# A change to a kernel

A Trainium2 kernel in Tile. Each change is traced through the code before it is run; then its result is given, and at the end why.

## The inputs

From the reference program:

~~~python
D_MODEL = 1024
BATCH = 1
SEQ = 128
DEPTH = 2
DEC_BATCH = 1
DEC_SEQ = 512
PAST_LEN = 128
GRID_W = 64
N_AH_LAYERS = (DEPTH + 1) // 2
N_ML_LAYERS = DEPTH // 2
A_HEADS = 4
A_KV_HEADS = 2
A_GROUP = A_HEADS // A_KV_HEADS
A_HEAD_DIM = 128
A_Q = A_HEADS * A_HEAD_DIM
A_KV = A_KV_HEADS * A_HEAD_DIM
Q_BLOCK = 128
ROPE_THETA = 10000.0
HY_CH = D_MODEL // 2
HY_BANDS = 8
HY_EMB = 1 + 2 * HY_BANDS
HY_W = 64
HY_TARGET = 1e-2
HY_FAST_PCT = 0.3
HY_SLOW_PCT = 1.5
HY_MAX_DECAY = math.log(HY_TARGET) / HY_FAST_PCT
HY_MIN_DECAY = math.log(HY_TARGET) / HY_SLOW_PCT
AH_IN = A_Q + 2 * A_KV + 3 * HY_CH
AH_OUT = A_Q + HY_CH
ML_HEADS = 8
ML_HEAD_DIM = D_MODEL // ML_HEADS
ML_W = ML_HEADS * ML_HEAD_DIM
ML_IN = 4 * ML_W + 4 * ML_HEADS
ML_CHUNK = 64
D_FF = 2816
NORM_EPS = 1e-6
NEG_BIG = -1e30
kernel_name = 'hybrid_diffusion_step'
~~~

The reference program's inputs, by name, type and shape:

~~~text
x_prompt: float32 [1, 128, 1024]
x_sample: float32 [1, 512, 1024]
cache_attn_k: float32 [1, 1, 128, 2, 128]
cache_attn_v: float32 [1, 1, 128, 2, 128]
state_mlstm_C: float32 [1, 1, 2, 8, 128, 128]
state_mlstm_n: float32 [1, 1, 2, 8, 128]
state_mlstm_m: float32 [1, 1, 2, 8]
c: float32 [1, 1024]
c_ctx: float32 [1024]
w_mod: float32 [2, 1024, 6144]
b_mod: float32 [2, 6144]
norm_mix_pre: float32 [2, 1024]
norm_mix_post: float32 [2, 1024]
norm_ffn_pre: float32 [2, 1024]
norm_ffn_post: float32 [2, 1024]
ffn_w_up: float32 [2, 1024, 5632]
ffn_conv_w: float32 [2, 3, 5632]
ffn_conv_b: float32 [2, 5632]
ffn_w_down: float32 [2, 2816, 1024]
ah_w_in: float32 [1, 1024, 2560]
ah_w_out: float32 [1, 1024, 1024]
attn_q_norm: float32 [1, 128]
attn_k_norm: float32 [1, 128]
hy_conv_w: float32 [1, 3, 1536]
hy_conv_b: float32 [1, 1536]
hy_w1: float32 [1, 17, 64]
hy_b1: float32 [1, 64]
hy_w2: float32 [1, 64, 64]
hy_b2: float32 [1, 64]
hy_w3: float32 [1, 64, 1024]
hy_b3: float32 [1, 1024]
hy_sin_freq: float32 [1, 2, 64]
hy_skip: float32 [1, 512]
ml_w_in: float32 [1, 1024, 4128]
ml_b_gates: float32 [1, 32]
ml_conv_w: float32 [1, 3, 2048]
ml_conv_b: float32 [1, 2048]
ml_head_norm: float32 [1, 1024]
ml_w_out: float32 [1, 1024, 1024]
~~~

## The kernel

This version passes the check below. Parts that the changes do not touch are left out, as marked.

~~~python
import math
from contextlib import ExitStack
import numpy as np
import concourse.bass as bass
import concourse.tile as tile
from concourse import mybir
from concourse._compat import with_exitstack
F32 = mybir.dt.float32
FR = mybir.dt.float32r
I32 = mybir.dt.int32
AF = mybir.ActivationFunctionType
ALU = mybir.AluOpType
AX = mybir.AxisListType
P = 128
D = 1024
KT = D // P
LS, LP = 512, 128
T = LS + LP
NTT = T // P
# ... lines 20 to 45 left out
NV = _n
# ... lines 47 to 91 stand in the diff
                self.advance()
# ... lines 93 to 105 stand in the diff
    rp = ctx.enter_context(tc.tile_pool(name="rp", bufs=11))
    pp = ctx.enter_context(tc.tile_pool(name="pp", bufs=45))
# ... lines 108 to 114 stand in the diff
            nc.sync.dma_start(t, src)
# ... lines 116 to 118 left out
    def row(name, dt=F32):
        return rp.tile([P, D], dt, tag="row", name=name)
# ... lines 121 to 145 stand in the diff
    nc.vector.memset(ones, 1.0)
# ... lines 147 to 163 left out
    def mm3(out, lhs, rhs, first=True, last=True):
        for q, (a, b) in enumerate(SPLIT3):
            MM(out, lhs[a], rhs[b], first and q == 0, last and q == 2)
    PARTS = ((0, CUT, P), (CUT, T, 512))
# ... lines 168 to 173 stand in the diff
                yield
    def fm_task(src, act, name, evac, needs=()):
        def run(w):
            od.need(needs)
            od.take("mm")
            ps = mm(name)
# ... lines 180 to 186 stand in the diff
        def early(n):
            def run(w):
                od.need(needs_a)
                od.take("mm")
                st[n] = (mm(specs[n][1]), w)
                yield from fm_part(st[n][0], w, act, 0)
            return Task(run, specs[n][0], hold=True)
        def late(n):
            def run(_):
                od.need(needs_b)
# ... lines 197 to 203 stand in the diff
    def tm_tasks(lhs, src, nk, tiles, name, finish, prep=None, needs=lambda k: ()):
        pss = {}
        def make(k):
            def run(w):
                od.need(needs(k))
                for i in tiles:
                    if k == 0:
# ... lines 211 to 216 stand in the diff
                            MM(pss[i][:, s], a[x], w[y][:, s], k == 0 and q == 0, k == nk - 1 and q == 2)
                    if k == nk - 1:
                        finish(pss[i], i)
                    yield
            return Task(run, src(k), prep=None if prep is None else (lambda: prep(k)))
# ... lines 222 to 239 left out
    def mod_gate(l, s, r):
        for g in range(2):
            t = row(f"gw{l}{s}{g}")
            for n in range(2):
                c = slice(n * 512, n * 512 + 512)
                yield "aux"
# ... lines 246 to 253 stand in the diff
        if s in (2, 5):
# ... lines 255 to 268 stand in the diff
            MM(pt[:, 2 * k : 2 * k + 2], r[0:5, k * P : (k + 1) * P], V("comb", 0, 2, 0, 5))
        m = const([P, KT, 2], f"mod_{l}{s}")
        pt3 = pt[:, 0:16].rearrange("p (k s) -> p k s", s=2)
        if s in (1, 4):
            g = V(("g_mix" if s == 1 else "g_ffn") + str(l), 0, 8).unsqueeze(2)
# ... lines 274 to 280 stand in the diff
        st = {}
        def make(n, k):
            def run(w):
# ... lines 284 to 289 stand in the diff
                           k == 0 and j == 0 and q == 0, k == 3 and j == 1 and q == 1)
                if k == 3:
                    if n == 0:
# ... lines 293 to 299 stand in the diff
            src = A["w_mod"][l, k * 256 : (k + 1) * 256, s * D + n * 512 : s * D + n * 512 + 512]
            return Task(run, src.rearrange("(j p) c -> p j c", p=P))
        return [make(n, k) for n in range(2) for k in range(4)]
    def new_act(name):
        return [(page(f"{name}h{k}", FR), page(f"{name}l{k}", FR)) for k in range(KT)]
    def pre_norm(x, i, l, s, act, name, key):
        g = 0 if i < 4 else 1
# ... lines 307 to 316 stand in the diff
            yield "aux"
            ps = aux(f"{name}t{b}")
            for q in range(4):
                k = 4 * b + q
                TR(ps[:, q * P : (q + 1) * P], sq[:, k * P : (k + 1) * P])
            sh, gs = mods[l, s], mods[l, s + 1]
            for q in range(4):
                k = 4 * b + q
                t = ps[:, q * P : (q + 1) * P]
                nc.vector.tensor_scalar(t, t, gs[:, k, g : g + 1], sh[:, k, g : g + 1], op0=ALU.mult, op1=ALU.add)
# ... lines 327 to 334 stand in the diff
        t = row(name + "t")
        ss = small(name + "ss", 1)
        nc.scalar.activation(t, ps, AF.Square, accum_out=ss)
# ... lines 338 to 353 stand in the diff
# ... lines 354 to 359 left out
        nc.vector.tensor_scalar(x, ps, V(bname, 0, 1, 0, HW), V(fname, 0, 1, 0, HW), op0=ALU.add, op1=ALU.mult)
# ... lines 361 to 372 left out
    def forward(ft, src_c, src_s, cols, C, S, name):
        n = cols.stop - cols.start
        for comp, src, dst in ((0, src_c, C), (1, src_s, S)):
# ... lines 376 to 385 left out
            if comp == 0:
# ... lines 387 to 394 stand in the diff
        for n, (fn, bn) in enumerate((("hf0", "hb1"), ("hf1", "hb2"))):
            yield "mm"
            ps = mm(f"hyp{n}")
# ... lines 398 to 408 stand in the diff
        for b in range(5):
# ... lines 410 to 417 left out
# ... lines 418 to 429 stand in the diff
            gc, gs = row(f"gc{ft}"), row(f"gs{ft}")
            yield from forward(ft, hs, hd, c, gc, gs, f"g{ft}")
            G.append((gc, gs))
        gp = row("gp")
        yield "mm"
        ps = mm("gpp")
# ... lines 436 to 442 stand in the diff
    def gated_value(i, z1, zv):
        vx[i] = page(f"vx{i}")
        nc.vector.tensor_tensor(vx[i][:, 0:T], z1[:, 0:T], zv[:, 0:T], op=ALU.mult)
# ... lines 446 to 459 stand in the diff
# ... lines 460 to 463 left out
    def inverse(i, ab, yp):
        ch = slice(i * P, (i + 1) * P)
        cl = (i % 2) * P
        ps = mm(f"iy{i}")
# ... lines 468 to 476 left out
        nc.vector.scalar_tensor_tensor(ys, ys, V("hskip", i), ps[:, 0:LS].rearrange("p (a t) -> p t a", a=2),
# ... lines 478 to 484 stand in the diff
        G, gp = hy["G"], hy["gp"]
        yield "mm"
        ps = mm("vpp")
        for q in range(2):
# ... lines 489 to 502 stand in the diff
            ab = [page(f"ab{hf}{q}")[:, 0:512] for q in range(4)]
            for ft in range(2):
# ... lines 505 to 518 left out
# ... lines 519 to 537 stand in the diff
    def attn_setup():
        at["rope"] = page("rope")[:, 0:512].rearrange("p (i a b) -> p i a b", i=4, a=2)
        nc.sync.dma_start(at["rope"], A["rope"])
        at["qkg"] = row("qkg")[:, 0:768].rearrange("p (a b) -> p a b", a=6)
# ... lines 542 to 551 left out
    def qkv_evac(ps, i):
        nc.scalar.copy(at["v"][i], ps[:, 768:1024])
        six = lambda x: x.rearrange("p (a b) -> p a b", a=6)
        sq = row(f"qsq{i}")
        n3 = six(sq[:, 0:768])
        nc.scalar.activation(sq[:, 0:768], ps[:, 0:768], AF.Square)
# ... lines 558 to 560 left out
# ... lines 561 to 573 stand in the diff
# ... lines 574 to 579 left out
# ... lines 580 to 589 stand in the diff
            pt = aux(f"qkt{i}{g}")
            for a in range(3):
                TR(pt[:, a * P : (a + 1) * P], o3[:, 3 * g + a, :])
            for a in range(3):
# ... lines 594 to 601 stand in the diff
        h, nm = 2 * kv + a, f"{2 * kv + a}{i}"
        tk = slice(i * P, (i + 1) * P)
        nk = 5 if i < 4 else 1
        ps = mm(f"s{nm}")
        q = [x[:, tk] for x in at["qT"][h]]
        if i < 4:
            mm3(ps[:, 0:512], q, [x[:, 0:LS] for x in at["kT"][kv]])
            mm3(ps[:, 512:640], q, [x[:, kv, :] for x in at["kc"]])
        else:
            mm3(ps[:, 0:P], q, [x[:, LS:T] for x in at["kT"][kv]])
        s = ps[:, 0 : nk * P]
        mx, su, rr = small(f"mx{nm}", 1), small(f"su{nm}", 1), small(f"rr{nm}", 1)
        nc.vector.tensor_reduce(mx, s, axis=AX.X, op=ALU.max)
# ... lines 615 to 628 stand in the diff
            pt = mm(f"pt{kv}{i}{a}")
            for b in range(nk):
# ... lines 631 to 637 stand in the diff
            h, tk = 2 * kv + a, slice(i * P, (i + 1) * P)
            po = aux(f"po{kv}{i}{a}")
            for b in range(nk):
                v = at["v"][(b if b < 4 else 5) if i < 4 else 4]
                MM(po[:, 0:P], v[:, kv * P : (kv + 1) * P], pth[u][:, b * P : (b + 1) * P], b == 0, b == nk - 1)
            del pth[u]
# ... lines 644 to 671 stand in the diff
# ... lines 672 to 678 left out
    def act_keys(tag, l, tiles):
        return [(tag, l, i) for i in tiles]
    def up_specs(l, act, hid):
        specs = []
        st = {}
        def gate(j):
            def f(ps):
                g = conv(ps, f"fw{l}", f"fb{l}", j, 2 * NJ, f"zg{l}{j}")
                nc.scalar.activation(g[:, 0:T], g[:, 0:T], AF.Gelu)
                st[j] = g
            return f
        def value(j):
            def f(ps):
                v = conv(ps, f"fw{l}", f"fb{l}", NJ + j, 2 * NJ, f"zu{l}{j}")
                hid[j] = page(f"hid{l}{j}")
                nc.gpsimd.tensor_tensor(hid[j][:, 0:T], st.pop(j)[:, 0:T], v[:, 0:T], op=ALU.mult)
# ... lines 695 to 730 left out
        def __init__(self, name):
            self.name, self.t = name, None
# ... lines 733 to 742 left out
    def gates(pg):
# ... lines 744 to 750 stand in the diff
# ... lines 751 to 757 left out
# ... lines 758 to 764 stand in the diff
            nc.vector.tensor_tensor_scan(d(b_[rows]), d(cm[rows]), d(lf[rows]), 0.0, ALU.mult, ALU.add)
            nc.vector.tensor_tensor_scan(d(m_[rows, 0:LS]), d(lf[rows, 0:LS]), d(gi[rows, 0:LS]),
# ... lines 767 to 773 stand in the diff
# ... lines 774 to 779 left out
# ... lines 780 to 786 stand in the diff
        nc.scalar.activation(ws, ws, AF.Exp)
# ... lines 788 to 794 stand in the diff
# ... lines 795 to 797 left out
        sel = cst.tile([104, R], FR, tag="sel", name="sel")
        nc.scalar.copy(sel, V("idst", 0, 40, 0, 104))
        wsd = page("wsd")[:R, 0:80].rearrange("p (d h c) -> p d h c", d=2, h=8)
# ... lines 801 to 807 stand in the diff
            ps = aux(f"colp{cc[0]}")
            for c in cc:
                for q, src in enumerate((aa, wi, em, wt)):
                    o = (c - cc[0]) * 160 + q * R
# ... lines 812 to 825 stand in the diff
    hp = {}
    def head_specs(h):
        def silu2(m, key, name):
            def f(ps):
                z = conv(ps, "mw", "mb", m, 16, "z" + name)
                th = page("t" + name)
                nc.scalar.activation(th[:, 0:T], z[:, 0:T], AF.Tanh, scale=0.5)
                nc.vector.scalar_tensor_tensor(z[:, 0:T], th[:, 0:T], 1.0, z[:, 0:T], op0=ALU.add, op1=ALU.mult)
                hp[h, key] = z
# ... lines 835 to 839 left out
        def ogate(ps):
# ... lines 841 to 847 stand in the diff
                (A["w_ml"][24 + h], f"mo{h}", ogate)]
    def head_mix(h):
# ... lines 850 to 853 left out
        ps = mm(f"vT{h}")
        for c in range(5):
# ... lines 856 to 864 stand in the diff
            TR(ps[:, c * P : (c + 1) * P], k[:, c * P : (c + 1) * P])
        kw = []
        for d in range(2):
            t = page(f"kw{h}{d}")
# ... lines 869 to 876 stand in the diff
            s = slice(c * P, (c + 1) * P)
# ... lines 878 to 885 stand in the diff
            yield "mm"
            mb = mm(f"mb{h}{d}")
            lhs = bc(sel[:, g : g + 1], [104, P])
            MM(mb[:, 0:LS], lhs, mhl[:, 0:LS])
            MM(mb[:, LS:T], lhs, mhl[:, LS:T])
            w = page(f"w{h}{d}")
            for c in range(5):
# ... lines 893 to 903 stand in the diff
            seq = list(range(4)) if d == 0 else [3, 2, 1, 0]
            cb = page(f"cb{nm}")[:, 0:516].rearrange("p (c e) -> p c e", c=4)
            nc.sync.dma_start(cb[:, seq[0], :], A["C0"][d, h])
            yield "aux"
            pd = aux(f"dl{nm}")
            for n in range(3):
                c = seq[n]
                MM(pd[:, n * 129 : n * 129 + 129], kw[d][:, c * P : (c + 1) * P], v1[:, c, :])
            for n in range(3):
# ... lines 913 to 919 stand in the diff
            MM(pc[:, P : P + 1], kw[d][:, LS:T], v1[:, 4, P : P + 1])
            co = page(f"co{nm}")
# ... lines 922 to 929 stand in the diff
            t4 = ps.rearrange("p (c e) -> p c e", c=4)
            for c in range(4):
# ... lines 932 to 939 stand in the diff
            for c in range(4):
                MM(i4[:, c, 0:129], w[:, c * P : (c + 1) * P], v1[:, c, :])
            yield "aux"
            pin = aux(f"pi{nm}")
# ... lines 944 to 951 stand in the diff
            nc.vector.tensor_tensor(dn, dn, col[:, :, 2, g], op=ALU.max)
            nc.vector.reciprocal(dn, dn)
            if d == 0:
                nc.vector.tensor_tensor(c5(hs[:, 0:T]), nu[:, :, 0:P], bc(dn.unsqueeze(2), [P, 5, P]), op=ALU.mult)
# ... lines 956 to 962 stand in the diff
        for c in range(5):
# ... lines 964 to 979 stand in the diff
    tasks = []
    act0 = Lazy("a0")
    tasks += mod_tasks(0, 0) + mod_tasks(0, 1)
    zz = {}
    def u_spec(m):
        def f(ps):
            z = conv(ps, "hw", "hb", m, 12, f"zh{m}")
            zz[m] = z
# ... lines 988 to 994 stand in the diff
    def hyena_rest():
        yield [("vt", i) for i in range(4)]
        yield from long_conv()
# ... lines 998 to 1002 left out
    for half in ((0, 1), (2, 3), (4,)):
        qs.append(tm_tasks(lambda k, i: [x[:, i * P : (i + 1) * P] for x in act0[k]],
                           lambda k: A["w_in0"][k * P : (k + 1) * P, 0:D], KT, half, f"qkv{half[0]}",
                           lambda ps, i: od.spawn(qkv_evac(ps, i))))
    def begin_attn(_):
        od.need([("mix", i) for i in range(4, 8)])
# ... lines 1009 to 1015 stand in the diff
    tasks += [Task(spawn_attn)] + md[12:]
    xs = [None] * NTT
# ... lines 1018 to 1047 left out
    def issue(n):
        while state["dma"] < min(n, len(wt_tasks)):
            t = wt_tasks[state["dma"]]
            t.raw = wp.tile([P, 1024], F32, tag="raw", name=f"wr{state['dma']}")
            three = len(t.src.shape) == 3
            nc.sync.dma_start(t.raw.rearrange("p (j c) -> p j c", j=2) if three else t.raw, t.src)
            state["dma"] += 1
# ... lines 1055 to 1077 left out
    nc.sync.dma_start(hy["w3"][: HW + 1, :], A["hy_w3"])
# ... lines 1079 to 1085 stand in the diff
        nc.sync.dma_start(hy["dfp"][:, 0:256], A["dft_p"])
        yield
    def prologue_x():
# ... lines 1089 to 1098 stand in the diff
        prefetch()
        for _ in t.run(t.w):
            od.pump()
        if t.src is not None and not t.hold:
# ... lines 1103 to 1143 left out
    row = np.repeat(np.arange(LS // 64), 64).astype(np.float32)
# ... lines 1145 to 1253 left out
~~~

## The check

Each version is built for the chip and then run in the instruction-level simulator with its race detector on. The run must end, and the outputs must be finite and agree with the reference within bounds. A version can fail by a data race, a semaphore race, a deadlock, NaN or inf, wrong values, a read of memory that it has not written, or a refusal by the build. The simulator fills memory that was never written with NaN and refuses most reads of bytes that still belong to an earlier tile. Tile gives a tile its slot at its first write; tiles of one tag take their slots in the order in which the code first writes them, while other ready work may be reordered; a deadlock over slots is found when the kernel is built.

## Change 1, to the kernel above

~~~diff
--- before.py
+++ after.py
@@ -47,45 +47,99 @@
 def bc(ap, shape):
     return ap.broadcast_to(list(shape))
 class Order:
+    LAT = 60.0
     def __init__(self):
-        self.clock = 0.0
+        self.t = dict.fromkeys(("PE", "DVE", "ACT", "POOL", "SP"), 0.0)
+        self.wrote = {}
+        self.last = {}
         self.sides = []
         self.ready = set()
         self.cap = {"mm": 3, "aux": 2}
-        self.side_cap = dict(self.cap)
-        self.live = {"mm": 0, "aux": 0}
-    def spawn(self, gen, delay=0.0):
-        self.sides.append([self.clock + delay, gen, ()])
-    def free(self, s):
-        if isinstance(s[2], str):
-            return self.live[s[2]] < self.side_cap[s[2]]
-        return all(k in self.ready for k in s[2])
-    def take(self, kind):
-        while self.live[kind] >= self.cap[kind]:
-            self.advance()
+        self.slots = {k: [0.0] * n for k, n in self.cap.items()}
+        self.fin = 0.0
+    @property
+    def clock(self):
+        return self.t["PE"]
+    @staticmethod
+    def blocks(ap):
+        d = ap.ap
+        pitch = d[0][0] or 1
+        lo = hi = ap.offset % pitch if pitch > 1 else 0
+        for st, n in d[1:]:
+            if st > 0:
+                hi += st * (n - 1)
+            else:
+                lo += st * (n - 1)
+        return ap.name, range(lo // P, hi // P + 1)
+    def avail(self, aps):
+        t = 0.0
+        for ap in aps:
+            nm, bl = self.blocks(ap)
+            w = self.wrote.get(nm)
+            if w:
+                t = max([t] + [w[q] for q in bl if q in w])
+        return t
+    def issue(self, eng, cost, outs, ins, lat=0.0):
+        t = max(self.t[eng], self.avail(ins) + self.LAT)
+        for o in outs:
+            t = max(t, self.last.get(o.name, (0.0, ""))[0] if self.last.get(o.name, (0.0, ""))[1] != eng else 0.0)
+        e = t + cost
+        self.t[eng] = e
+        f = e + lat
+        for o in outs:
+            nm, bl = self.blocks(o)
+            w = self.wrote.setdefault(nm, {})
+            for q in bl:
+                w[q] = f
+        for o in list(outs) + list(ins):
+            x = self.last.get(o.name)
+            if x is None or x[0] < f:
+                self.last[o.name] = (f, eng)
+        self.fin = max(self.fin, f)
+    def spawn(self, gen, after=()):
+        self.sides.append([max(self.clock, self.avail(after)), gen, ()])
+    def when(self, s):
+        r = s[2]
+        if isinstance(r, str):
+            return max(s[0], min(self.slots[r])) if self.slots[r] else None
+        return s[0] if all(k in self.ready for k in r) else None
     def step(self, s):
+        keep, self.fin = self.fin, 0.0
         s[2] = ()
         try:
             d = next(s[1])
         except StopIteration:
             self.sides = [x for x in self.sides if x is not s]
+            self.fin = keep
             return
+        s[0] = max(self.fin, s[0])
         if isinstance(d, (list, str)):
             s[2] = d
-        else:
-            s[0] = self.clock + (d or 0.0)
+        elif d is not None:
+            s[0] = self.clock + d
+        self.fin = keep
     def pump(self):
         while True:
-            due = [s for s in self.sides if s[0] <= self.clock and self.free(s)]
-            if not due:
+            for s in self.sides:
+                w = self.when(s)
+                if w is not None and w <= self.clock:
+                    self.step(s)
+                    break
+            else:
                 return
-            self.step(due[0])
+    def first(self):
+        return min(((w, n) for n, w in enumerate(map(self.when, self.sides)) if w is not None), default=(None, 0))
     def advance(self):
-        ok = [x for x in self.sides if self.free(x)]
-        assert ok, (self.live, [(x[1].__name__, x[2]) for x in self.sides])
-        s = min(ok, key=lambda x: x[0])
-        self.clock = max(self.clock, s[0])
-        self.step(s)
+        w, n = self.first()
+        assert w is not None, [(x[1].__name__, x[2]) for x in self.sides]
+        self.step(self.sides[n])
+    def until(self, t):
+        self.pump()
+        while True:
+            w, n = self.first()
+            if w is None or w >= max(t, self.clock):
+                return
+            self.step(self.sides[n])
     def need(self, keys):
         for k in keys:
             while k not in self.ready:
@@ -93,13 +147,74 @@
     def drain(self):
         while self.sides:
             self.advance()
+    def take(self, kind):
+        while not self.slots[kind]:
+            self.advance()
+        self.until(min(self.slots[kind]))
+    def got(self, kind, ap):
+        assert self.slots[kind], ap.name
+        t = min(self.slots[kind])
+        self.slots[kind].remove(t)
+        self.last[ap.name] = (t, "")
+    def gave(self, kind, ap):
+        self.slots[kind].append(self.last[ap.name][0])
+class Lane:
+    def __init__(self, od, engine, key):
+        self.od, self.engine, self.key = od, engine, key
+    def cost(self, op, outs, ins):
+        n = 1
+        for d in max(outs + ins, key=lambda a: a.free_size()).shape[1:]:
+            n *= d
+        psum = any(str(a.space) == bass.MemoryType.PSUM for a in outs + ins)
+        if self.key == "DVE":
+            if op in ("tensor_scalar", "tensor_copy") and not psum:
+                return 0.52 * n + 70 + (60 if len(ins) > 1 else 0)
+            return 1.04 * n + (130 if psum else 70)
+        if self.key == "ACT":
+            return 0.833 * n + 95 + (145 if len(ins) > 1 else 0)
+        if op == "tensor_tensor":
+            return 2.3 * n + 25
+        return 1.05 * n + 25
+    def __getattr__(self, op):
+        f = getattr(self.engine, op)
+        def call(*args, **kw):
+            r = f(*args, **kw)
+            isap = lambda a: hasattr(a, "free_size")
+            aps = [a for a in args if isap(a)]
+            ins = aps[1:] + [a for k, a in kw.items() if isap(a) and k != "accum_out"]
+            outs = aps[:1] + [a for k, a in kw.items() if k == "accum_out"]
+            if op == "dma_start":
+                t = self.od.t
+                n = outs[0].nbytes()
+                self.od.issue("SP", 70.0, [], [])
+                self.od.dma = max(getattr(self.od, "dma", 0.0), self.od.t["SP"], self.od.avail(ins)) + n / 400.0
+                f_ = self.od.dma + 2000.0
+                for o in outs:
+                    nm, bl = self.od.blocks(o)
+                    w = self.od.wrote.setdefault(nm, {})
+                    for q in bl:
+                        w[q] = f_
+                self.od.fin = max(self.od.fin, f_)
+                return r
+            self.od.issue(self.key, self.cost(op, outs, ins), outs, ins)
+            LOG.append((r.ins.name, self.key, self.od.t[self.key]))
+            return r
+        self.__dict__[op] = call
+        return call
+LOG = []
 class Task:
     def __init__(self, run, src=None, prep=None, hold=False):
         self.run, self.src, self.prep, self.hold = run, src, prep, hold
         self.w = None
+class Bunch:
+    def __init__(self, nc, od):
+        self.tensor = nc.tensor
+        self.vector, self.scalar = Lane(od, nc.vector, "DVE"), Lane(od, nc.scalar, "ACT")
+        self.gpsimd, self.sync = Lane(od, nc.gpsimd, "POOL"), Lane(od, nc.sync, "SP")
 @with_exitstack
 def hybrid_step(ctx: ExitStack, tc: tile.TileContext, A: dict, O: dict):
-    nc = tc.nc
+    od = Order()
+    nc = Bunch(tc.nc, od)
     ctx.enter_context(tc.manual_schedule())
     cst = ctx.enter_context(tc.tile_pool(name="cst", bufs=1))
     wp = ctx.enter_context(tc.tile_pool(name="wp", bufs=3))
@@ -108,7 +223,6 @@
     sp = ctx.enter_context(tc.tile_pool(name="sp", bufs=24))
     mmp = ctx.enter_context(tc.tile_pool(name="mmp", bufs=3, space=bass.MemoryType.PSUM))
     auxp = ctx.enter_context(tc.tile_pool(name="auxp", bufs=2, space=bass.MemoryType.PSUM))
-    od = Order()
     def const(shape, name, src=None, dt=F32):
         t = cst.tile(shape, dt, tag=name, name=name)
         if src is not None:
@@ -121,25 +235,26 @@
     def small(name, n=64, dt=F32):
         return sp.tile([P, 64], dt, tag="sm", name=name)[:, :n]
     def mm(name):
-        assert od.live["mm"] < 3, name
-        od.live["mm"] += 1
-        return mmp.tile([P, 1024], F32, tag="mm", name=name)
+        t = mmp.tile([P, 1024], F32, tag="mm", name=name)
+        od.got("mm", t)
+        return t
     def aux(name):
-        assert od.live["aux"] < 2, name
-        od.live["aux"] += 1
-        return auxp.tile([P, 512], F32, tag="aux", name=name)
-    def done(kind):
-        od.live[kind] -= 1
+        t = auxp.tile([P, 512], F32, tag="aux", name=name)
+        od.got("aux", t)
+        return t
     def MM(out, lhsT, rhs, start=True, stop=True):
-        nc.tensor.matmul(out, lhsT, rhs, start=start, stop=stop)
+        r = nc.tensor.matmul(out, lhsT, rhs, start=start, stop=stop)
         n = 1
         for d in rhs.shape[1:]:
             n *= d
         t = max(107.0, n / 2.4 + 2.5)
-        od.clock += t if rhs.dtype == FR else max(214.0, 4 * n / 2.4 + 5.0)
+        t = t if rhs.dtype == FR else max(214.0, 4 * n / 2.4 + 5.0)
+        od.issue("PE", t, [out], [lhsT, rhs], 100.0)
+        LOG.append((r.ins.name, "PE", od.t["PE"]))
     def TR(out, in_, idn=None):
-        nc.tensor.transpose(out, in_, ident if idn is None else idn)
-        od.clock += 107.0
+        r = nc.tensor.transpose(out, in_, ident if idn is None else idn)
+        od.issue("PE", 107.0, [out], [in_], 100.0)
+        LOG.append((r.ins.name, "PE", od.t["PE"]))
     vec = const([P, NV], "vec", A["vec"])
     ident = const([P, P], "ident", A["ident"])
     ones = const([P, P], "ones")
@@ -168,6 +283,8 @@
     def fm_part(ps, w, act, part):
         c0, c1, o = PARTS[part]
         for k in range(KT):
+            if k % 2 == 0:
+                od.until(od.avail([x[:, k * P : (k + 2) * P] for x in w] + [x[:, c0:c1] for x in act[k] + act[k + 1]]))
             mm3(ps[:, o : o + c1 - c0], [x[:, k * P : (k + 1) * P] for x in w],
                 [x[:, c0:c1] for x in act[k]], k == 0, k == KT - 1)
             if k % 2:
@@ -180,7 +297,7 @@
             yield from fm_part(ps, w, act, 0)
             yield from fm_part(ps, w, act, 1)
             evac(ps[:, P : P + T])
-            done("mm")
+            od.gave("mm", ps)
         return Task(run, src)
     def fm_head(specs, act, needs_a, needs_b):
         st = [None] * len(specs)
@@ -197,7 +314,7 @@
                 ps, w = st[n]
                 yield from fm_part(ps, w, act, 1)
                 specs[n][2](ps[:, P : P + T])
-                done("mm")
+                od.gave("mm", ps)
                 release()
             return Task(run)
         return [early(n) for n in range(len(specs))] + [late(n) for n in range(len(specs))]
@@ -211,6 +328,7 @@
                         od.take("mm")
                         pss[i] = mm(f"{name}_{i}")
                     a = lhs(k, i)
+                    od.until(od.avail(list(w) + list(a)))
                     for q, (x, y) in enumerate(SPLIT3):
                         for n in range(2):
                             s = slice(n * 512, n * 512 + 512)
@@ -246,8 +364,8 @@
                 pb = aux(f"modb{l}{s}{g}{n}")
                 MM(pb, bc(V("comb", g, 1, 0, 5), [5, P]), r[0:5, c])
                 nc.scalar.copy(t[:, c], pb)
-                done("aux")
-                yield 900
+                od.gave("aux", pb)
+                yield
             mods[l, s, g] = t
         od.ready.add(("mod", l, s))
     def mod_finish(l, s, r, later):
@@ -255,14 +373,14 @@
             post = row(f"modn{l}{s}")
             nc.sync.dma_start(post[0:5, :], A["post_mix" if s == 2 else "post_ffn"][l])
             nc.vector.tensor_tensor(r[0:5, :], r[0:5, :], post[0:5, :], op=ALU.mult)
-            yield 3000
+            yield
             if later:
                 mods[l, s] = r
                 od.ready.add(("modr", l, s))
             else:
                 yield from mod_gate(l, s, r)
             return
-        yield 2500
+        yield
         yield "aux"
         pt = aux(f"modt{l}{s}")
         for k in range(KT):
@@ -274,7 +392,7 @@
             nc.vector.scalar_tensor_tensor(m, pt3, 1.0, bc(g, [P, KT, 2]), op0=ALU.add, op1=ALU.mult)
         else:
             nc.vector.tensor_copy(m, pt3)
-        done("aux")
+        od.gave("aux", pt)
         mods[l, s] = m
         od.ready.add(("mod", l, s))
     def mod_tasks(l, s, later=False):
@@ -284,6 +402,7 @@
                 if k == 0:
                     od.take("aux")
                     st["acc"] = aux(f"mod{l}{s}{n}")
+                od.until(od.avail(w))
                 for j in range(2):
                     for q in range(2):
                         MM(st["acc"][0:4, :], cs[:, 2 * k + j, :], w[q][:, j * 512 : j * 512 + 512],
@@ -293,7 +412,7 @@
                         st["r"] = row(f"modr{l}{s}")
                         nc.sync.dma_start(st["r"][4:5, :], A["b_mod"][l : l + 1, s * D : (s + 1) * D])
                     nc.scalar.copy(st["r"][0:4, n * 512 : n * 512 + 512], st["acc"][0:4, :])
-                    done("aux")
+                    od.gave("aux", st["acc"])
                     if n == 1:
                         od.spawn(mod_finish(l, s, st["r"], later))
                 yield
@@ -307,10 +426,10 @@
         sq = row(name + "sq")
         ss = small(name + "ss", 1)
         nc.scalar.activation(sq, x, AF.Square, accum_out=ss)
-        yield 1200
+        yield
         r = rsqrt(ss, 1, 1.0 / D, name)
         nc.scalar.mul(sq, x, r)
-        yield 2300
+        yield
         yield [("mod", l, s), ("mod", l, s + 1)]
         tk = slice(i * P, (i + 1) * P)
         for b in range(2):
@@ -327,8 +446,8 @@
             for q in range(4):
                 k = 4 * b + q
                 split(act[k][0][:, tk], act[k][1][:, tk], ps[:, q * P : (q + 1) * P])
-            done("aux")
-            yield 300
+            od.gave("aux", ps)
+            yield
         od.ready.add(key)
     def boundary(ps, i, l, s, xs, nxt, name, key):
         g = 0 if i < 4 else 1
@@ -338,16 +457,16 @@
         if xs[i] is None:
             xs[i] = row(f"x{i}")
             nc.sync.dma_start(xs[i], A["x"][i * P : (i + 1) * P, :])
-        yield 1200
+        yield
         r = rsqrt(ss, 1, 1.0 / D, name)
         yield [("mod", l, s)]
         nc.vector.scalar_tensor_tensor(t, ps, r, mods[l, s, g], op0=ALU.mult, op1=ALU.mult)
-        done("mm")
+        od.gave("mm", ps)
         nc.vector.tensor_tensor(xs[i], xs[i], t, op=ALU.add)
         if nxt is None:
             nc.sync.dma_start(O["y"][i * P : (i + 1) * P, :], xs[i])
             return
-        yield 3300
+        yield
         yield from pre_norm(xs[i], i, l + (s == 5), 3 if s == 2 else 0, nxt, name + "n", key)
     pi2 = 2.0 * math.pi
     C1 = 6.28125
@@ -387,8 +506,8 @@
                 nc.vector.tensor_tensor(dst[:, n : 2 * n], ps[:, 0:n], t, op=ALU.subtract)
             else:
                 nc.vector.scalar_tensor_tensor(dst[:, n : 2 * n], ps[:, 0:n], -1.0, t, op0=ALU.mult, op1=ALU.add)
-            done("mm")
-            yield 1000
+            od.gave("mm", ps)
+            yield
     def filters():
         z, w, w3 = hy["z"], hy["w"], hy["w3"]
         src, wt = z[:HE], w[:HE, 0:HW]
@@ -398,11 +517,11 @@
             MM(ps[:HW, 0:512], wt, src[:, 0:512])
             MM(ps[:HW, 512:T], wt, src[:, 512:T])
             x = sin_arg(ps[:HW, 0:T], fn, bn, f"hys{n}")
-            done("mm")
+            od.gave("mm", ps)
             h = page(f"hyh{n}")
             nc.scalar.activation(h[:HW, :T], x, AF.Sin)
             src, wt = h[:HW], w[:HW, HW : 2 * HW]
-            yield 6500
+            yield
         nc.vector.memset(h[HW : HW + 1, :T], 1.0)
         hs, hd = [], []
         c = slice(0, HC)
@@ -418,12 +537,12 @@
             nc.scalar.copy(fb[:, c], ps[:, 512:1024])
             nc.vector.tensor_tensor(s_[:, c], ps[:, 0:512], fb[:, c], op=ALU.add)
             nc.vector.tensor_tensor(d_[:, c], ps[:, 0:512], fb[:, c], op=ALU.subtract)
-            done("mm")
+            od.gave("mm", ps)
             nc.gpsimd.tensor_tensor(s_[:, c], s_[:, c], win[:, c], op=ALU.mult)
             nc.gpsimd.tensor_tensor(d_[:, c], d_[:, c], win[:, c], op=ALU.mult)
             hs.append(s_)
             hd.append(d_)
-            yield 600
+            yield
         yield 2500
         G = []
         for ft in range(2):
@@ -436,7 +555,7 @@
         for q, s_ in enumerate((hs[4], hd[4])):
             MM(ps[:, q * 512 : q * 512 + 512], hy["dfp"][:, q * P : (q + 1) * P], s_[:, c])
         nc.scalar.copy(gp, ps)
-        done("mm")
+        od.gave("mm", ps)
         hy["G"], hy["gp"] = G, gp
         od.ready.add("G")
     vx, vt, yv, mix = {}, {}, {}, {}
@@ -446,14 +565,14 @@
         if not vt:
             for b in range(5):
                 vt[b] = page(f"vt{b}")
-        yield 4500
+        yield
         yield "mm"
         ps = mm(f"vxt{i}")
         for b in range(5):
             TR(ps[:, b * P : (b + 1) * P], vx[i][:, block(b)])
         for b in range(5):
             nc.scalar.copy(vt[b][:, i * P : (i + 1) * P], ps[:, b * P : (b + 1) * P])
-        done("mm")
+        od.gave("mm", ps)
         od.ready.add(("vt", i))
     def load_idft():
         hy["dfi"] = [row(f"dfi{q}") for q in range(2)]
@@ -478,7 +597,7 @@
                                        op0=ALU.mult, op1=ALU.add)
         nc.vector.scalar_tensor_tensor(vx[i][:, LS:T], vx[i][:, LS:T], V("hskip", i), ps[:, LS:T],
                                        op0=ALU.mult, op1=ALU.add)
-        done("mm")
+        od.gave("mm", ps)
         od.ready.add(("y", i))
     def long_conv():
         yield ["G"]
@@ -489,14 +608,14 @@
             MM(ps[:, q * 512 : q * 512 + 512], hy["dfp"][:, q * P : (q + 1) * P], vt[4][:, 0:HC])
         vp = row("vpc")
         nc.scalar.copy(vp, ps)
-        done("mm")
+        od.gave("mm", ps)
         yp = (page("ypr")[:, 0:512], page("ypi")[:, 0:512])
         for n, (u, v, op) in enumerate(((0, 512, ALU.subtract), (512, 0, ALU.add))):
             tq = page(f"vpt{n}")[:, 0:512]
             nc.vector.tensor_tensor(yp[n], vp[:, 0:512], gp[:, u : u + 512], op=ALU.mult)
             nc.gpsimd.tensor_tensor(tq, vp[:, 512:1024], gp[:, v : v + 512], op=ALU.mult)
             nc.vector.tensor_tensor(yp[n], yp[n], tq, op=op)
-        yield 600
+        yield
         pend = None
         for hf in range(2):
             cols = slice(hf * 256, hf * 256 + 256)
@@ -519,19 +638,19 @@
                 nc.vector.tensor_tensor(ab[2][:, o], m1[:, a], m1[:, b], op=ALU.subtract)
                 nc.vector.tensor_tensor(ab[1][:, o], C[:, a], C[:, b], op=ALU.subtract)
                 nc.vector.tensor_tensor(ab[3][:, o], C[:, a], C[:, b], op=ALU.add)
-                yield 4000
+                yield
             if hf == 0:
                 load_idft()
-            yield 3000
+            yield
             for i in (2 * hf, 2 * hf + 1):
                 yield "mm"
                 inverse(i, ab, yp)
-                yield 500
+                yield
     def hy_out(i, z):
         yield [("y", i)]
         nc.gpsimd.tensor_tensor(z[:, 0:T], z[:, 0:T], vx[i][:, 0:T], op=ALU.mult)
         mix[4 + i] = (page(f"mxh{4 + i}", FR), page(f"mxl{4 + i}", FR))
-        yield 3000
+        yield
         split(mix[4 + i][0][:, 0:T], mix[4 + i][1][:, 0:T], z[:, 0:T])
         od.ready.add(("mix", 4 + i))
     at = {}
@@ -561,13 +680,13 @@
         nc.vector.tensor_tensor(n3, six(ps[:, 0:768]), bc(r.unsqueeze(2), [P, 6, P]), op=ALU.mult)
         if i == 4:
             nc.sync.dma_start(O["new_v"], at["v"][i])
-        done("mm")
-        yield 2500
+        od.gave("mm", ps)
+        yield
         nc.vector.tensor_tensor(n3, n3, at["qkg"], op=ALU.mult)
         if i == 4:
             nc.sync.dma_start(O["new_k"], sq[:, 512:768])
             o3 = n3
-            yield 1500
+            yield
         else:
             o = row(f"qro{i}")
             o3 = six(o[:, 0:768])
@@ -580,10 +699,10 @@
             nc.gpsimd.tensor_tensor(u, x1, s, op=ALU.mult)
             nc.vector.tensor_tensor(o3[:, :, 0:64], x1, c, op=ALU.mult)
             nc.vector.tensor_tensor(o3[:, :, 64:128], x2, c, op=ALU.mult)
-            yield 1500
+            yield
             nc.vector.tensor_tensor(o3[:, :, 0:64], o3[:, :, 0:64], t, op=ALU.subtract)
             nc.vector.tensor_tensor(o3[:, :, 64:128], o3[:, :, 64:128], u, op=ALU.add)
-            yield 2500
+            yield
         tk = slice(i * P, (i + 1) * P)
         for g in range(2):
             yield "aux"
@@ -594,8 +713,8 @@
                 h = 3 * g + a
                 dst = at["qT"][h] if h < NH else at["kT"][h - NH]
                 split(dst[0][:, tk], dst[1][:, tk], pt[:, a * P : (a + 1) * P])
-            done("aux")
-            yield 300
+            od.gave("aux", pt)
+            yield
         od.ready.add(("qk", i))
     scale = DH ** -0.5
     def scores(kv, i, a):
@@ -615,14 +734,11 @@
         nc.vector.tensor_scalar(mx, mx, -scale, None, op0=ALU.mult)
         p = page(f"p{nm}")[:, 0 : nk * P]
         nc.scalar.activation(p, s, AF.Exp, bias=mx, scale=scale, accum_out=su)
-        done("mm")
+        od.gave("mm", ps)
         return p, su, rr
     def attend():
         units = [(kv, i, a) for kv in range(2) for i in range(NTT) for a in range(2)]
-        pth = {}
-        def weights(p, su, rr):
-            nc.vector.reciprocal(rr, su)
-            nc.vector.tensor_scalar(p, p, rr, None, op0=ALU.mult)
+        pth, seen = {}, {}
         def transposed(u, p):
             kv, i, a = u
             nk = 5 if i < 4 else 1
@@ -631,7 +747,7 @@
                 TR(pt[:, b * P : (b + 1) * P], p[:, b * P : (b + 1) * P])
             pth[u] = page(f"pt{kv}{i}{a}")
             nc.scalar.copy(pth[u][:, 0 : nk * P], pt[:, 0 : nk * P])
-            done("mm")
+            od.gave("mm", pt)
         def values(u):
             kv, i, a = u
             nk = 5 if i < 4 else 1
@@ -644,28 +760,27 @@
             if h not in mix:
                 mix[h] = (page(f"mxh{h}", FR), page(f"mxl{h}", FR))
             split(mix[h][0][:, tk], mix[h][1][:, tk], po[:, 0:P])
-            done("aux")
-            if i == NTT - 1:
+            od.gave("aux", po)
+            seen[h] = seen.get(h, 0) + 1
+            if seen[h] == NTT:
                 od.ready.add(("mix", h))
-        yield [("qk", j) for j in range(NTT)]
-        live = {}
-        n = len(units)
-        for t in range(n + 3):
-            if t < n:
-                yield "mm"
-                live[t] = scores(*units[t])
-                yield 300
-            if 0 <= t - 1 < n:
-                weights(*live[t - 1])
-            if 0 <= t - 2 < n:
-                yield "mm"
-                transposed(units[t - 2], live[t - 2][0])
-                del live[t - 2]
-                yield 300
-            if 0 <= t - 3 < n:
-                yield "aux"
-                values(units[t - 3])
-                yield 300
+        def unit(u):
+            kv, i, a = u
+            nk = 5 if i < 4 else 1
+            yield [("qk", j) for j in (range(NTT - 1) if i < 4 else (4,))]
+            yield "mm"
+            p, su, rr = scores(*u)
+            yield
+            nc.vector.reciprocal(rr, su)
+            nc.vector.tensor_scalar(p, p, rr, None, op0=ALU.mult)
+            yield
+            yield "mm"
+            transposed(u, p)
+            yield
+            yield "aux"
+            values(u)
+        for u in units:
+            od.spawn(unit(u))
     def out_proj(mix, wname, order, l, nxt, xs, halves, name):
         r = []
         key = lambda k: ("mix", l, order[k]) if l else ("mix", order[k])
@@ -744,7 +859,7 @@
         gi, gf = page("gi")[:R, :T], page("gf")[:R, :T]
         nc.scalar.activation(gi, pg[0:R], AF.Identity, bias=V("gb", 0, 1, 0, R))
         nc.scalar.activation(gf, pg[64 : 64 + R], AF.Identity, bias=V("gb", 0, 1, 64, 64 + R))
-        od.spawn(gate_chain(gi, gf), 500)
+        od.spawn(gate_chain(gi, gf))
     def gate_chain(gi, gf):
         cm = page("cm")[:R, :T]
         nc.sync.dma_start(cm, A["cmask"])
@@ -758,7 +873,7 @@
         nc.vector.scalar_tensor_tensor(t1, gf, -1.0, gf, op0=ALU.mult, op1=ALU.max)
         nc.scalar.activation(t1, t1, AF.Exp, scale=-1.0)
         nc.scalar.activation(t1, t1, AF.Ln, bias=1.0)
-        yield 3000
+        yield
         nc.vector.scalar_tensor_tensor(lf, gf, 0.0, t1, op0=ALU.min, op1=ALU.subtract)
         f8, b8 = slice(0, 8), slice(32, 40)
         for rows, d in ((f8, lambda ap: ap), (b8, lambda ap: ap[:, ::-1])):
@@ -767,7 +882,7 @@
                                          V("m0", 0, 1, rows.start, rows.stop), ALU.add, ALU.max)
             nc.vector.tensor_tensor_scan(d(m_[rows, LS:T]), d(lf[rows, LS:T]), d(gi[rows, LS:T]), 0.0,
                                          ALU.add, ALU.max)
-            yield 2500
+            yield
         nc.sync.dma_start(O["new_m"][0:8, :], m_[0:8, T - 1 : T])
         nc.sync.dma_start(O["new_m"][8:16, :], m_[32:40, LS : LS + 1])
         nc.vector.tensor_copy(mp[f8, 0:1], V("m0", 0, 1, 0, 8))
@@ -780,7 +895,7 @@
         ng, aa = page("negM")[:R, :T], page("aa")[:R, :T]
         nc.vector.tensor_tensor(ng, b_, m_, op=ALU.subtract)
         nc.vector.tensor_tensor(aa, gi, b_, op=ALU.subtract)
-        yield 2500
+        yield
         wi, em, wt = page("wi")[:R, :T], page("em")[:R, :T], page("wt")[:R, :T]
         nc.vector.tensor_tensor(c5(wi), c5(ng), bc(mp.unsqueeze(2), [R, 5, P]), op=ALU.add)
         nc.vector.tensor_tensor(c5(wt), c5(aa), bc(dm.unsqueeze(2), [R, 5, P]), op=ALU.add)
@@ -788,7 +903,7 @@
         nc.scalar.activation(em, m_, AF.Exp, scale=-1.0)
         nc.scalar.activation(wi, wi, AF.Exp)
         nc.scalar.activation(wt, wt, AF.Exp)
-        yield 2500
+        yield
         nc.vector.tensor_scalar(wi, wi, 0.5, None, op0=ALU.mult)
         nc.vector.tensor_scalar(wt, wt, 0.5 * kscale, None, op0=ALU.mult)
         mhl = page("mhl", FR)[:104, :T]
@@ -801,7 +916,7 @@
         for d in range(2):
             nc.vector.tensor_tensor(wsd[:, d], bc(ident[:R, 32 * d : 32 * d + 8].unsqueeze(2), [R, 8, 5]),
                                     bc(ws.unsqueeze(1), [R, 8, 5]), op=ALU.mult)
-        yield 2000
+        yield
         col = row("col")[:, 0:800].rearrange("p (c q g) -> p c q g", c=5, q=4)
         for cc in ((0, 1, 2), (3, 4)):
             yield "aux"
@@ -812,14 +927,14 @@
                     TR(ps[:, o : o + R], src[:, c * P : (c + 1) * P], ident[:R, :R])
             nc.scalar.copy(col[:, cc[0] : cc[-1] + 1],
                            ps[:, 0 : 160 * len(cc)].rearrange("p (c q g) -> p c q g", c=len(cc), q=4))
-            done("aux")
-            yield 300
+            od.gave("aux", ps)
+            yield
         yield "aux"
         ps = aux("wsp")
         MM(ps[:, 0:80], ones[:R, :], wsd.rearrange("p d h c -> p (d h c)"))
         wsb = cst.tile([P, 2, 8, 5], F32, tag="wsb", name="wsb")
         nc.scalar.copy(wsb.rearrange("p d h c -> p (d h c)"), ps[:, 0:80])
-        done("aux")
+        od.gave("aux", ps)
         ml.update(mhl=mhl, sel=sel, col=col, wsb=wsb)
         od.ready.add("gates")
     mix1 = {}
@@ -841,7 +956,7 @@
             o = page(f"mos{h}")
             nc.scalar.activation(o[:, 0:T], ps, AF.Tanh, scale=0.5)
             hp[h, "o"] = o
-            od.spawn(head_mix(h), 500)
+            od.spawn(head_mix(h), [o[:, 0:T]])
         return [(A["w_ml"][h], f"mq{h}", silu2(h, "q", f"mq{h}")),
                 (A["w_ml"][8 + h], f"mk{h}", silu2(8 + h, "k", f"mk{h}")),
                 (A["w_ml"][16 + h], f"mv{h}", value),
@@ -856,9 +971,9 @@
             TR(ps[:, c * P : (c + 1) * P], v[:, c * P : (c + 1) * P])
         v1 = page(f"v1{h}")[:, 0:645].rearrange("p (c e) -> p c e", c=5)
         nc.scalar.copy(v1[:, :, 0:P], c5(ps[:, 0:T]))
-        done("mm")
+        od.gave("mm", ps)
         nc.gpsimd.memset(v1[:, :, P : P + 1], 1.0)
-        yield 1000
+        yield
         yield "mm"
         ps = mm(f"kT{h}")
         for c in range(5):
@@ -869,8 +984,8 @@
             nc.vector.tensor_tensor(c5(t[:, 0:T]), c5(ps[:, 0:T]),
                                     bc(col[:, :, 3, 32 * d + h].unsqueeze(2), [P, 5, P]), op=ALU.mult)
             kw.append(t)
-        done("mm")
-        yield 2000
+        od.gave("mm", ps)
+        yield
         yield "mm"
         ps = mm(f"ST{h}")
         for c in range(5):
@@ -878,8 +993,8 @@
             MM(ps[:, s], k[:, s], q[:, s])
         ssb = page(f"ss{h}")
         nc.scalar.activation(ssb[:, 0:T], ps[:, 0:T], AF.Copy, scale=0.25 * kscale)
-        done("mm")
-        yield 1000
+        od.gave("mm", ps)
+        yield
         ww = []
         for d in range(2):
             g = 32 * d + h
@@ -893,11 +1008,11 @@
                 s = slice(c * P, (c + 1) * P)
                 nc.vector.scalar_tensor_tensor(w[:, s], mb[:, s], col[:, c, 0, g : g + 1], msk[:, d, :],
                                                op0=ALU.add, op1=ALU.add)
-            done("mm")
+            od.gave("mm", mb)
             nc.scalar.activation(w[:, 0:T], w[:, 0:T], AF.Exp)
             nc.gpsimd.tensor_tensor(w[:, 0:T], w[:, 0:T], ssb[:, 0:T], op=ALU.mult)
             ww.append(w)
-            yield 1500
+            yield
         hs = page(f"hs{h}")
         for d in range(2):
             g, w, nm = 32 * d + h, ww[d], f"{h}{d}"
@@ -913,7 +1028,7 @@
                 c = seq[n]
                 nc.vector.scalar_tensor_tensor(cb[:, seq[n + 1], :], cb[:, c, :], wsb[:, d, h, c : c + 1],
                                                pd[:, n * 129 : n * 129 + 129], op0=ALU.mult, op1=ALU.add)
-            done("aux")
+            od.gave("aux", pd)
             yield "aux"
             pc = aux(f"pc{nm}")
             MM(pc[:, 0:P], v1[:, 4, 0:P], kw[d][:, LS:T])
@@ -922,8 +1037,8 @@
             nc.scalar.copy(co[:, 0:P], pc[:, 0:P])
             nc.sync.dma_start(O["new_C"][d, h], co[:, 0:P])
             nc.vector.tensor_copy(ml["n"][:, 8 * d + h : 8 * d + h + 1], pc[:, P : P + 1])
-            done("aux")
-            yield 1500
+            od.gave("aux", pc)
+            yield
             yield "mm"
             nu = page(f"nu{nm}")[:, 0:645].rearrange("p (c e) -> p c e", c=5)
             ps = mm(f"it{nm}")
@@ -932,8 +1047,8 @@
                 MM(t4[:, c, 0:129], q[:, c * P : (c + 1) * P], cb[:, c, :])
             nc.vector.tensor_tensor(nu[:, 0:4, :], t4[:, :, 0:129],
                                     bc(col[:, 0:4, 1, g].unsqueeze(2), [P, 4, 129]), op=ALU.mult)
-            done("mm")
-            yield 1200
+            od.gave("mm", ps)
+            yield
             yield "mm"
             ps = mm(f"in{nm}")
             i4 = ps.rearrange("p (c e) -> p c e", c=4)
@@ -944,8 +1059,8 @@
             MM(pin[:, 0:129], w[:, LS:T], v1[:, 4, :])
             nc.vector.tensor_tensor(nu[:, 0:4, :], nu[:, 0:4, :], i4[:, :, 0:129], op=ALU.add)
             nc.scalar.copy(nu[:, 4, :], pin[:, 0:129])
-            done("mm")
-            done("aux")
+            od.gave("mm", ps)
+            od.gave("aux", pin)
             dn = small(f"dn{nm}", 5)
             den = nu[:, :, P : P + 1].rearrange("p c e -> p (c e)")
             nc.vector.scalar_tensor_tensor(dn, den, -1.0, den, op0=ALU.mult, op1=ALU.max)
@@ -956,7 +1071,7 @@
             else:
                 nc.vector.tensor_tensor(nu[:, :, 0:P], nu[:, :, 0:P], bc(dn.unsqueeze(2), [P, 5, P]), op=ALU.mult)
                 nc.gpsimd.tensor_tensor(c5(hs[:, 0:T]), c5(hs[:, 0:T]), nu[:, :, 0:P], op=ALU.add)
-            yield 1500
+            yield
         yield 2500
         ss = small(f"hss{h}", 5)
         sq = page(f"hsq{h}")
@@ -964,16 +1079,16 @@
             s = slice(c * P, (c + 1) * P)
             nc.scalar.activation(sq[:, s], hs[:, s], AF.Square, accum_out=ss[:, c : c + 1])
         nc.gpsimd.tensor_scalar(o[:, 0:T], o[:, 0:T], 0.5, 0.5, op0=ALU.mult, op1=ALU.add)
-        yield 2000
+        yield
         r = rsqrt(ss, 5, 1.0 / DH, f"hn{h}")
         nc.vector.tensor_tensor(c5(hs[:, 0:T]), c5(hs[:, 0:T]), bc(r.unsqueeze(2), [P, 5, P]), op=ALU.mult)
-        yield 2500
+        yield
         yield "mm"
         ps = mm(f"hT{h}")
         for c in range(5):
             TR(ps[:, c * P : (c + 1) * P], hs[:, c * P : (c + 1) * P])
         nc.vector.scalar_tensor_tensor(o[:, 0:T], ps[:, 0:T], V("mnorm", h), o[:, 0:T], op0=ALU.mult, op1=ALU.mult)
-        done("mm")
+        od.gave("mm", ps)
         mix1[h] = (page(f"mmh{h}", FR), page(f"mml{h}", FR))
         split(mix1[h][0][:, 0:T], mix1[h][1][:, 0:T], o[:, 0:T])
         od.ready.add(("mix", 1, h))
@@ -988,7 +1103,7 @@
             if m >= 8:
                 od.spawn(gated_value(m - 8, zz.pop(m - 4), zz.pop(m)))
                 if m == 11:
-                    od.spawn(hyena_rest(), 6000)
+                    od.spawn(hyena_rest())
             elif m < 4:
                 od.spawn(hy_out(m, zz.pop(m)))
         return (A["w_u"][m], f"u{m}", f)
@@ -1009,7 +1124,7 @@
         attn_setup()
         yield
     def spawn_attn(_):
-        od.spawn(attend(), 9000)
+        attend()
         yield
     md = [t for s in (2, 3, 4) for t in mod_tasks(0, s)]
     tasks += qs[0][:-1] + [Task(begin_attn)] + qs[0][-1:] + qs[1] + weave(qs[2], md[:12], 0)
@@ -1079,7 +1194,7 @@
     issue(3)
     hy["dft"] = [row(f"dft{q}") for q in range(2)]
     hy["dfp"] = page("dftp")
-    od.spawn(filters(), 1000)
+    od.spawn(filters())
     def load_filters():
         for q in range(2):
             nc.sync.dma_start(hy["dft"][q], A["dft_s"][q])
@@ -1089,10 +1204,10 @@
         for i in range(NTT):
             x = row(f"xa{i}")
             nc.sync.dma_start(x, A["x"][i * P : (i + 1) * P, :])
-            od.spawn(pre_norm(x, i, 0, 0, act0(), f"pn0_{i}", ("am", 0, i)), 3000)
-            yield 4000
-    od.spawn(load_filters(), 3000)
-    od.spawn(prologue_x(), 6000)
+            od.spawn(pre_norm(x, i, 0, 0, act0(), f"pn0_{i}", ("am", 0, i)), [x])
+            yield
+    od.spawn(load_filters())
+    od.spawn(prologue_x())
     for t in tasks:
         if t.src is not None:
             state["cur"] = wt_tasks.index(t)
~~~

### Trace

1. Hunks in diff order.
- `Order`: the `live` counters go. Per-engine times `t`, per-tile `wrote`/`last`, and free lists `slots` (3 for "mm", 2 for "aux") arrive.
- `got`, `gave`, `until`, `Lane` and `Bunch` are new and `take` is rewritten; `nc` becomes the wrapper.
- `mm`/`aux` call `od.got`; every `done(kind)` becomes `od.gave(kind, tile)`.
- `MM`/`TR` feed `od.issue`.
- `od.until(...)` is added in `fm_part`, `tm_tasks` and `mod_tasks`.
- Fixed `yield N` becomes `yield` in the row and page chains.
- `attend` becomes 20 generators, one per `(kv, i, a)`.
- Spawn delays go in the prologue, `gates`, heads, `hyena_rest` and attention.
- Pool sizes (`rp` 11, `pp` 45, `sp` 24, `mmp` 3, `auxp` 2), shapes and arithmetic do not change.

2. What the wrapper emits. `r = f(*args, **kw)` calls the real engine method with the same arguments, once, and returns its result. No engine, operand or dtype changes. The rest is Python bookkeeping, so Tile still creates all dependencies; what a new order could bring is a read emitted before its write, which would read memory not yet written. With `manual_schedule` the emission order decides slots, so order is what needs checking.

3. PSUM accounting. Does each `gave` follow the last access?
- `fm_task`: `evac(...)` then `gave`.
- `boundary`: the `scalar_tensor_tensor` reading `ps`, then `gave`.
- `scores`: the Exp activation, then `gave`.
- `transposed`: `nc.scalar.copy(pth[u]...)`, then `gave("mm", pt)`.
- `values`: `split(... po ...)`, then `gave`.
- `head_mix`: `ps` and `pin` are both given after the add and the copy.
- `mod_tasks`: copy of `acc`, then `gave`.

Every tile is given once. At most 3 "mm" tiles of [P,1024] F32 (4 KiB, two banks each) and 2 "aux" tiles of one bank are live: 8 banks, as the pools have. That closes.

4. Does `take` leave a slot? It loops until `slots[kind]` is non-empty, then calls `until(min(...))`, which may step sides that take slots. `got` then asserts. Most sides take and give within one step (`transposed`, `scores`, `inverse`, `values`, `mod_gate`). The exception is `ps = mm(f"in{nm}")` followed by `yield "aux"`. After that yield, `s[0]` is the matmul end plus 100, later than `clock`, so `until` can return with the slot still held.

To empty the list during head tasks, where `fm_task` holds none at its `take`, three `head_mix` generators must stand at that point together. A new one is spawned only after four `fm_task`s, each about 8*3*(162.5+109.2) = 6.5 us, so about 26 us apart. At layer 1's `out_proj` the second take happens with one tile held and would need two heads parked at once. This is possible in form but not a natural state. The window is about 100 ns of model time, unless aux is exhausted.

5. Can `advance` meet no runnable side? Its assert fires if all sides wait on empty lists or missing keys. When `tm_tasks` holds two "mm" tiles, one remains, and attention units need one at a time. `boundary` tiles wait for `("mod", l, s)`, whose `mod_gate` needs only "aux". `mod_tasks` holds one aux of two, so one is left. No closed wait appears in the printed lines.

6. Prologue order. Does `filters` read `hy["dft"]` before `load_filters` writes it? Sides are `filters`, `load_filters`, `prologue_x`, all at time 0. `pump` steps `filters` first: `yield "mm"`, then `hyp0` matmuls, the sine chain, and `yield` with `s[0]` at the end of the activation, beyond `clock`. The scan then reaches `load_filters`, whose one step issues `dma_start(hy["dft"][q], ...)` and `dfp`. `forward` comes after `hyp1`, five window steps and `yield 2500`. The write precedes the read.

7. Rows in the prologue, 11 slots. `prologue_x` yields with `s[0]` at the DMA finish, at least 1311 + 2000 ns later, so `xa(i+1)` is requested when `xa(i)` arrives. `pre_norm` needs Square and mul, about 0.95 and 1.1 us on ScalarE. When i = 4: `dft` 2, `sq` 5, `xa4` 1 and `modr00`/`modr01` 2 make 10. That fits, though by one. `filters` reaches its `gc`/`gs` rows later than before, because each window step now waits for two GpSimd products (2*1.2 us), by when the mods are near ready and the `sq` rows drain.

8. Attention order and values. A unit with `i < 4` needs ("qk", 0..3) and reads `kT[:, 0:LS]`, `q[:, tk]`, `kc` and `v` of tiles 0..3 and 5. With `i == 4` it needs ("qk", 4) and reads `LS:T` and `v[4]`. `qkv_evac(i)` copies `v[i]` before its first yield and splits all heads before `od.ready.add(("qk", i))`. Where `kc` and `v[5]` are written is left out, but `attn_setup` precedes these units.

`seen[h]` counts 5 completions, so ("mix", h) is added only when all five token tiles of `mixh`/`mixl` are written, even out of order. The old test `i == NTT - 1` would have been wrong here; the new one is right. The last trip, (1, 4, 1), uses nk = 1 and the same path.

9. Pages in attention. Could 20 units each hold a `p`? A score step needs an "mm" slot whose model time is the end of the previous Exp, so three scores can be outstanding. `transposed` competes for the same slots. On equal times `first` picks the smaller list index, and `pump` also scans older units first. Live `p` stays around 3 to 5 and `pth` a few. Beside qT/kT 12, mix 16 and rope 1, that is below 45; the remaining pages come from left-out lines.

10. Pages in the mLSTM heads. Around head 6: activations 16, `mix1` of heads 0..5 12, `mhl` 1, one head in flight (q, k, v1, kw 2, ss, w 2, hs, cb, nu, o) about 12, and the next head's z/t about 3. That is about 44 of 45. The old fixed delays summed to about 23 us, against about 26 us per head of matmuls; the modelled chain is longer than the old delays. If a chain lags into the next head's, a page slot would be asked for before its holder's last reader is emitted, a slot deadlock where no other page can come free and that reader stands behind the request on the same engine or depends on work that does. The peak items do not all coincide: v is dead after `vT`, k after `ST` and `kw`, and `cb` and `co` are transient. `until` also steps sides in modelled time order, so the chain advances during matmuls. The exact total depends on left-out lines and cannot be closed.

11. Stale names. `done` and `side_cap` are removed, and every printed user is replaced. `attend()` no longer yields and is called directly, while `spawn_attn` still yields. `act[k + 1]` with k even reaches at most 7. `od` is created before `Bunch`. The race rules on PSUM are untouched: the Trainium skill's PSUM page asks for guarding by bank and quadrant, and Tile still orders each tile.

12. Weighing. No printed line gives a certain fault. The riskiest new access is the out-of-order attention write into `mix[h]`, closed by `if seen[h] == NTT`. The residual risks are page or row pressure ending in a slot deadlock, then the assert in `got`. The forecast is a pass, with deadlock as the alternative.

Verdict before the run: it passes the check (chance of passing: 60 in 100).

### Result

The version deadlocked.

~~~text
DeadlockException: Deadlock detected!
Tile wr12_287 (needed by I-288, InstDMACopy from kernel.py::181) is waiting for a slot of tag 'raw' of pool 'wp' (bufs=3); all of that tag's slots are held by wr10_232, wr11_242, wr9_221.
Tile pn0_3sq_273 (needed by I-275, InstActivation from kernel.py::181) is waiting for a slot of tag 'row' of pool 'rp' (bufs=11); all of that tag's slots are held by dft0_104, dft1_105, hyw3_93, modr00_214, pn0_0sq_207, pn0_1sq_246, pn0_2sq_268, xa1_205, xa2_244, xa3_266, xa4_271.
If the tiles on a line above must be live at the same time, raise bufs= for their tag or give some of them another tag.
  line 1356, in kernel: with tile.TileContext(nc) as tc:
~~~

## Trying a fix

The message has 11 "row" slots held: dft0, dft1, hyw3, modr00, xa1 to xa4 and pn0_0sq to pn0_2sq. pn0_3sq gets none. Step 7 leaves out hyw3 and assumes one live xa. Lane charges SP 70 ns, not tied to PE time, and adds DMA latency outside `od.dma`, so arrivals can lie about 1311 ns apart. ScalarE's modelled end can be later than the next arrival. After Square, pre_norm's bare `yield` then sorts behind newer xa loads and Squares, so xa1's last reader, `nc.scalar.mul(sq, x, r)`, comes after pn0_3sq's request. The wr12 line is likely a consequence. The change replaced 4000 and 1200 in prologue_x and pre_norm. A repair can order each xa request behind the previous mul; the gc/gs rows in filters need the same kind of gate.

~~~diff
--- before.py
+++ after.py
@@ -430,4 +430,5 @@
         r = rsqrt(ss, 1, 1.0 / D, name)
         nc.scalar.mul(sq, x, r)
+        od.ready.add(("scaled", name))
         yield
         yield [("mod", l, s), ("mod", l, s + 1)]
@@ -545,4 +546,5 @@
             yield
         yield 2500
+        yield [("am", 0, i) for i in range(NTT)]
         G = []
         for ft in range(2):
@@ -1206,5 +1208,5 @@
             nc.sync.dma_start(x, A["x"][i * P : (i + 1) * P, :])
             od.spawn(pre_norm(x, i, 0, 0, act0(), f"pn0_{i}", ("am", 0, i)), [x])
-            yield
+            yield [("scaled", f"pn0_{i}")]
     od.spawn(load_filters())
     od.spawn(prologue_x())
~~~

With one xa live, the prologue peaks at dft 2, hyw3 1, xa4 1, sq 5 and one modr: 10 of 11 rows, or 11 if both modr rows overlap. The gate before `G = []` frees the five sq rows before gc, gs and gp are asked for; filters holds no PSUM there, so it closes no circle. It keeps hs and hd pages live somewhat longer. Row or page pressure in the later attention and head chains, which this deadlock hid, remains the main risk. Chance of passing: 48 in 100.

The patched version passed the check.

The pass bears out the row fault; the patched version was not run on a chip. The gate on `("scaled", ...)` cures it: each x tile after the first is asked for only once the scaling of the one before has been written. The cause's "need the same kind of gate" for gc/gs claims more than is shown: no run tested the hunk before `G = []` alone. It holds the filter transforms back behind all five norms.

## Why change 1 failed

The rule, from the task: a tile takes its slot at its first write, in written order within a tag, so every request needs the releases it depends on to come from work that can run before it. Before the change, `yield 4000` spaced the x requests, with the Square due 3000 and the scaling 4200 after each. When the fifth `sq` was due, only its own x was live.

On a chip. The build stops while the instructions are being ordered, so no program exists and nothing reaches a chip.

The trace in hindsight. Step 7 went wrong. It counted "`dft` 2, `sq` 5, `xa4` 1" plus two `modr` as 10 and omitted the row of `hy["w3"]`, although its load `nc.sync.dma_start(hy["w3"][: HW + 1, :], A["hy_w3"])` is printed. No printed line gives its tag; the message does. With it the count is 11, with none spare.

The step also allowed for only one x tile. It put each request "at least 1311 + 2000 ns" after the last, but the 2000 ns is not added to `od.dma`, so after the first load the modelled arrivals can lie about 1311 ns apart. One norm's Square and `mul` take 948 and 1093 ns of modelled ScalarE time, so the loads run ahead, and the message has four x tiles live. In `first` and `pump` a tie goes to the side listed earlier, which puts `prologue_x` ahead of the norm it has just spawned. With the omitted row counted, a second live x at the step's peak would make 12.

Step 12 named a slot deadlock over rows as a risk but ranked a pass first.

The risks left open in steps 4 and 10, the assert in `got` and page pressure in the heads, rest on lines the patched version keeps. It passed with them.

To carry over. When fixed delays that paced tile requests are replaced by modelled times, list every holder of the tag at the peak, including long-lived constants. Then check by hand, ties included, whether the loader runs ahead of the work that frees its tiles.
